# A change to a kernel

A Trainium2 kernel in Tile. Each change is traced through the code before it is run; then its result is given, and at the end why.

## The inputs

From the reference program:

~~~python
D_MODEL = 1024
BATCH = 1
SEQ = 1024
DEPTH = 2
N_MIXERS = 2
N_A_LAYERS = (DEPTH + 1) // 2
N_B_LAYERS = DEPTH // 2
NORM_EPS = 1e-5
D_FF = 4 * D_MODEL
N_MOD = 6
S5_WIDTH = D_MODEL
S5_GROUP = 16
S5_GROUPS = S5_WIDTH // S5_GROUP
S5_STATE = 64
S5_CHUNK = 128
S5_DT_MIN = 0.001
S5_DT_MAX = 0.1
M2_D_INNER = 2 * D_MODEL
M2_HEADDIM = 64
M2_HEADS = M2_D_INNER // M2_HEADDIM
M2_GROUPS = 4
M2_HPG = M2_HEADS // M2_GROUPS
M2_STATE = 128
M2_CONV = 4
M2_CHUNK = 128
M2_CONV_DIM = M2_D_INNER + 2 * M2_GROUPS * M2_STATE
M2_IN_DIM = M2_D_INNER + M2_CONV_DIM + M2_HEADS
M2_DT_MIN = 0.001
M2_DT_MAX = 0.1
kernel_name = 'hybrid_s5_ssd_adaln_trunk'
~~~

The reference program's inputs, by name, type and shape:

~~~text
x: float32 [1, 1024, 1024]
c: float32 [1, 1024]
ada_w: float32 [2, 1024, 6144]
ada_b: float32 [2, 6144]
norm_mix_g: float32 [2, 1024]
norm_mlp_g: float32 [2, 1024]
mlp_w1: float32 [2, 1024, 4096]
mlp_w2: float32 [2, 4096, 1024]
s5_w_in: float32 [1, 1024, 1024]
s5_lambda_re: float32 [1, 64, 64]
s5_lambda_im: float32 [1, 64, 64]
s5_log_dt: float32 [1, 64]
s5_b_re: float32 [1, 64, 64, 16]
s5_b_im: float32 [1, 64, 64, 16]
s5_c_re: float32 [1, 64, 16, 64]
s5_c_im: float32 [1, 64, 16, 64]
s5_d: float32 [1, 1024]
s5_w_glu: float32 [1, 1024, 2048]
s5_b_glu: float32 [1, 2048]
m2_w_in: float32 [1, 1024, 5152]
m2_conv_w: float32 [1, 4, 3072]
m2_conv_b: float32 [1, 3072]
m2_dt_bias: float32 [1, 32]
m2_a_log: float32 [1, 32]
m2_d: float32 [1, 32]
m2_norm_g: float32 [1, 2048]
m2_w_out: float32 [1, 2048, 1024]
final_norm_g: float32 [1024]
~~~

## The kernel

This version passes the check below. Parts that the changes do not touch are left out, as marked.

~~~python
import math
import struct
from contextlib import ExitStack
from types import SimpleNamespace
import concourse.bass as bass
import concourse.tile as tile
from concourse import mybir
from concourse.masks import make_identity
from concourse._compat import with_exitstack
F32 = mybir.dt.float32
F32R = mybir.dt.float32r
I32 = mybir.dt.int32
AF = mybir.ActivationFunctionType
ALU = mybir.AluOpType
PSUM = bass.MemoryType.PSUM
DRAM = bass.MemoryType.DRAM
P = 128
D = 1024
L = 1024
HT = 512
KT = D // P
EARLY = 5
DOWN = "b11", "t3", "t2", "b22", "t1", "t4", "b21"
UPS = 14
EPS = 1e-5
MAGIC = 12582912.0
TWO_PI = 6.283185
C_ADAB = 0
C_GMIX = 96
C_GMLP = 112
C_GFIN = 128
C_BGLU = 136
C_CONVW = 152
C_CONVB = 248
C_D = 272
C_NG = 288
C_N = 304
def bits(v):
    return struct.unpack("I", struct.pack("f", v))[0]
def unbits(v):
    return struct.unpack("f", struct.pack("I", v))[0]
def half_of(half):
    return slice(half * HT, half * HT + HT)
def blk(i, n=P):
    return slice(i * n, i * n + n)
def psum(K):
    K.turn += 1
    i = K.turn % (6 if K.wide else 4)
    if i >= 4:
        return K.pw.tile([P, 512], F32, tag="pw", name="pd")
    return (K.ps if i < 2 or not K.psb else K.psb).tile([P, 512], F32, tag="ps", name="pd")
def psw(K):
    return K.pw.tile([P, 512], F32, tag="pw", name="pm")
def tmp(K, name):
    return K.tmp.tile([P, 512], F32, tag="t", bufs=6, name=name)
def split(K, hi, lo, src):
    K.nc.scalar.copy(hi, src)
    K.nc.vector.tensor_tensor(lo, src, hi.bitcast(F32), op=ALU.subtract)
def unit(K, src, n=1024):
    return unit_of(K, unit_raw(K, src, n), n)
def unit_raw(K, src, n=1024):
    raw = K.raw.tile([P, 1024], F32, tag="raw", name="raw")[:, 0:n]
    K.nc.sync.dma_start(raw, src)
    return raw
def unit_of(K, raw, n=1024):
    K.wturn = (K.wturn + 1) % len(K.wring)
    wt = K.wring[K.wturn]
    hi = wt.tile([P, 1024], F32R, tag="whi", name="whi")[:, 0:n]
    lo = wt.tile([P, 1024], F32R, tag="wlo", name="wlo")[:, 0:n]
    split(K, hi, lo, raw)
    return hi, lo
def unit_ring(K, *pools):
    K.wring, K.wturn = list(pools), -1
def mm3(K, ps, terms, start=True, stop=True, more=False):
    n = len(terms)
    for i, (wh, wl, xh, xl) in enumerate(terms):
        K.nc.tensor.matmul(ps, wh, xh, start=start and i == 0, stop=False, skip_group_check=more)
        K.nc.tensor.matmul(ps, wh, xl, start=False, stop=False, skip_group_check=more)
        K.nc.tensor.matmul(ps, wl, xh, start=False, stop=stop and i == n - 1, skip_group_check=more)
def project(K, u, h, half, p=None, ks=range(KT)):
    p = p or psum(K)
    wh, wl = u
    terms = [(wh[:, blk(k)], wl[:, blk(k)], *h[k][half]) for k in ks]
    mm3(K, p, terms, ks[0] == 0, ks[-1] == KT - 1)
    return p
def rsqrt(K, y, v):
    V = K.nc.vector
    n = v.shape[1]
    i = K.tmp.tile([P, n], I32, tag="rsi", name="rsi")
    t = K.tmp.tile([P, n], F32, tag="rst", name="rst")
# ... lines 91 to 98 left out
def pss(K):
    return K.pss.tile([P, 512], F32, tag="pss", name="pn")
def spread(K, y, bank=pss):
    pb = bank(K)
    for j in range(4):
        K.nc.tensor.matmul(pb[:, blk(j)], y[:, j:j + 1].to_broadcast([P, P]), K.ident, start=True, stop=True)
    return pb
def rstd_half(K, xs, bank=pss, between=lambda: None):
    nc = K.nc
    ss = tmp(K, "ss")
    for k, xa in enumerate(xs):
        if k == 0:
            nc.scalar.activation(ss, xa, AF.Square)
        else:
            sq = tmp(K, "sq")
            nc.scalar.activation(sq, xa, AF.Square)
            nc.vector.tensor_tensor(ss, ss, sq, op=ALU.add)
    pt = pss(K)
    for j in range(4):
        nc.tensor.matmul(pt[:, j:j + 1], ss[:, blk(j)], K.ones, start=True, stop=True)
    v = K.tmp.tile([P, 4], F32, tag="rsv", name="rsv")
    nc.vector.tensor_scalar(v, pt[:, 0:4], 1.0 / D, EPS, op0=ALU.mult, op1=ALU.add)
    y = K.tmp.tile([P, 4], F32, tag="rsy", name="rsy")
    rsqrt(K, y, v)
    between()
    return spread(K, y, bank)
def rstd_first(K, x, load):
    nc = K.nc
    pr = [psw(K), psw(K)]
    for k in range(KT):
        load(k)
        for f in range(2):
            sq = tmp(K, "sq")
            nc.scalar.activation(sq, x[k][f], AF.Square)
            nc.tensor.matmul(pr[f][0:1], K.ones, sq, start=k == 0, stop=k == KT - 1)
    pt = columns(K, pr, 8)
    v = K.tmp.tile([P, 8], F32, tag="rfv", name="rfv")
    nc.vector.tensor_scalar(v, pt[:, 0:8], 1.0 / D, EPS, op0=ALU.mult, op1=ALU.add)
    y = K.tmp.tile([P, 8], F32, tag="rfy", name="rfy")
    rsqrt(K, y, v)
    return [spread(K, y[:, f * 4:f * 4 + 4], psw) for f in range(2)]
def norm_steps(K, x, half, each, bank, order):
    nc = K.nc
    ss = K.br.tile([P, HT], F32, tag="ss", name="ss", bufs=1)
    for n, k in enumerate(order):
        if n == 0:
            nc.scalar.activation(ss, x[k][half], AF.Square)
        else:
            sq = tmp(K, "sq")
            nc.scalar.activation(sq, x[k][half], AF.Square)
            nc.vector.tensor_tensor(ss, ss, sq, op=ALU.add)
        yield
    yield
    pt = bank(K)
    for j in range(4):
        nc.tensor.matmul(pt[:, j:j + 1], ss[:, blk(j)], K.ones, start=True, stop=True)
    v = K.tmp.tile([P, 4], F32, tag="rsv", name="rsv")
    nc.vector.tensor_scalar(v, pt[:, 0:4], 1.0 / D, EPS, op0=ALU.mult, op1=ALU.add)
    y = K.tmp.tile([P, 4], F32, tag="rsy", name="rsy")
    rsqrt(K, y, v)
# ... lines 159 to 164 left out
def norm_tile(K, x, h, pb, G, sh):
    t = tmp(K, "nt")
    K.nc.vector.scalar_tensor_tensor(t, x, G, pb, op0=ALU.mult, op1=ALU.mult)
    shift_split(K, t, h, sh)
def shift_split(K, t, h, sh):
    hi, lo = h
    K.nc.scalar.activation(hi, t, AF.Identity, bias=sh)
    K.nc.vector.scalar_tensor_tensor(lo, t, sh, hi.bitcast(F32), op0=ALU.add, op1=ALU.subtract)
def h_tile(K, k, half, s, dtype=F32R):
    nm = f"h{k}{half}{'hl'[s]}"
    return K.hp.tile([P, HT], dtype, tag=nm, name=nm)
def h_half(K, h, half):
    for k in range(KT):
        h[k][half] = (h_tile(K, k, half, 0), h_tile(K, k, half, 1))
def h_new():
    return [[None, None] for _ in range(KT)]
def x_tiles(pool, order=range(KT)):
    x = h_new()
    for k in order:
        for f in range(2):
            x[k][f] = pool.tile([P, HT], F32, tag=f"x{k}{f}", name=f"x{k}{f}")
    return x
def x_load(K, x, src, ks=range(KT)):
    for k in ks:
        for f in range(2):
            K.nc.sync.dma_start(x[k][f], src[k, :, half_of(f)])
def together(main, other, ratio):
    for _ in main:
        for _ in range(ratio):
            next(other, None)
def drain(gen):
    for _ in gen:
        pass
def mod_rows(K, pool, c):
    nc = K.nc
    t = K.raw.tile([P, 1024], F32, tag="raw", name="craw")
    nc.sync.dma_start(t, c.to_broadcast([P, D]))
    K.cond = pool.tile([P, D], F32, name="cond")
    nc.scalar.activation(K.cond, t, AF.Tanh, scale=0.5)
    nc.vector.scalar_tensor_tensor(K.cond, K.cond, 1.0, t, op0=ALU.add, op1=ALU.mult)
def mod_setup(K):
    nc = K.nc
    cc, tc = K.tmp.tile([P, 8], F32, tag="cc", name="cc"), K.tmp.tile([P, 8], F32, tag="ct", name="ct")
    nc.sync.dma_start(cc, K.io.ccol)
    nc.scalar.activation(tc, cc, AF.Tanh, scale=0.5)
    K.condc = K.const.tile([P, 8], F32, name="condc")
    nc.vector.scalar_tensor_tensor(K.condc, tc, 1.0, cc, op0=ALU.add, op1=ALU.mult)
    K.mod = K.const.tile([P, 96], F32, name="mod")
    K.G = K.const.tile([P, 32], F32, name="G")
def mod_block(K, ada, i, j):
    nc = K.nc
    o = i * 48 + j * 8
    acc = K.tmp.tile([P, 8], F32, tag="macc", name="macc")
    for k in range(8):
        mod_dot(K, ada[i, j * 8 + k], acc[:, k:k + 1])
        if k < 7:
            yield
    m = K.mod[:, o:o + 8]
    nc.vector.scalar_tensor_tensor(
        m, acc, 0.5, K.cst[:, C_ADAB + o:C_ADAB + o + 8], op0=ALU.mult, op1=ALU.add
    )
    if j in (1, 4):
        s = i * 2 + (j == 4)
        g0 = (C_GMLP if j == 4 else C_GMIX) + i * 8
        nc.vector.scalar_tensor_tensor(
            K.G[:, s * 8:s * 8 + 8], m, 1.0, K.cst[:, g0:g0 + 8], op0=ALU.add, op1=ALU.mult
        )
    yield
def mod_dot(K, w, acc):
    pool, bufs = (K.adap, 2) if K.adap else (K.raw, 4)
    r = pool.tile([P, 1024], F32, tag="ada" if K.adap else "raw", name="ada", bufs=bufs)
    K.nc.sync.dma_start(r, w)
    K.nc.vector.scalar_tensor_tensor(r, r, 1.0, K.cond, op0=ALU.mult, op1=ALU.mult, accum_out=acc)
def columns(K, rows, n):
    nc = K.nc
    row = K.wt.tile([P, 1024], F32, tag="whi", name="row")
    for f, r in enumerate(rows):
        nc.scalar.copy(row[0:1, half_of(f)], r[0:1])
    pt = pss(K)
    for j in range(n):
        nc.tensor.matmul(pt[:, j:j + 1], row[0:1, blk(j)], K.ones[0:1], start=True, stop=True)
    return pt
def mod_shift(K, w):
    nc = K.nc
    rows = [psum(K), psum(K)]
    for k in range(KT):
        r = K.raw.tile([P, 1024], F32, tag="raw", name="ada")
        nc.sync.dma_start(r, w[k])
        for f in range(2):
            nc.tensor.matmul(
                rows[f][0:1], K.condc[:, k:k + 1], r[:, half_of(f)], start=k == 0, stop=k == KT - 1
            )
        yield
    pt = columns(K, rows, 8)
    nc.vector.scalar_tensor_tensor(
        K.mod[:, 0:8], pt[:, 0:8], 0.5, K.cst[:, C_ADAB:C_ADAB + 8], op0=ALU.mult, op1=ALU.add
    )
def mod_gate(K, ada, k):
    V = K.nc.vector
    acc = K.tmp.tile([P, 1], F32, tag="mac1", name="mac1")
    mod_dot(K, ada[0, 16 + k], acc)
    m = K.mod[:, 16 + k:17 + k]
    V.scalar_tensor_tensor(m, acc, 0.5, K.cst[:, C_ADAB + 16 + k:C_ADAB + 17 + k], op0=ALU.mult, op1=ALU.add)
    V.tensor_scalar(K.g1h[:, k:k + 1], m, 0.5, None, op0=ALU.mult)
def mods(K, ada, i, js):
    for j in js:
        yield from mod_block(K, ada, i, j)
def modv(K, i, j):
    return K.mod[:, i * 48 + j * 8:i * 48 + j * 8 + 8]
def up_save(K, x, half, save):
    for k in range(KT):
        K.nc.gpsimd.dma_start(save[k, :, half_of(half)], x[k][half])
def up_first(K, x, G, sh, save):
    nc, V = K.nc, K.nc.vector
    h = h_new()
    h_half(K, h, 0)
    up_save(K, x, 0, save)
    pb = rstd_half(K, [x[k][0] for k in range(KT)])
    for k in range(KT):
        t, (hi, lo) = x[k][0], h[k][0]
        V.scalar_tensor_tensor(t, t, G[:, k:k + 1], pb, op0=ALU.mult, op1=ALU.mult)
        nc.scalar.activation(hi, t, AF.Identity, bias=sh[:, k:k + 1])
        V.scalar_tensor_tensor(lo, t, sh[:, k:k + 1], hi.bitcast(F32), op0=ALU.add, op1=ALU.subtract)
    return SimpleNamespace(b11=[h[k][0] for k in range(4)], b21=[h[4 + k][0] for k in range(4)])
def up_second(K, pan, pool, x, G, sh, save):
    nc, V = K.nc, K.nc.vector
    def panel(nm):
        return [
            tuple(pool.tile([P, HT], F32R, tag=f"{nm}{j}{s}", name=f"{nm}{j}{s}") for s in "hl") for j in range(4)
        ]
# ... lines 295 to 298 left out
    dsh = K.tmp.tile([P, 4], F32, tag="dsh", name="dsh")
# ... lines 300 to 303 left out
    for j in range(4):
# ... lines 305 to 309 left out
        V.scalar_tensor_tensor(t2, t22, sh[:, 4 + j:5 + j], t11, op0=ALU.add, op1=ALU.subtract)
        split(K, *pan.t2[j], t2)
        V.scalar_tensor_tensor(t21, t21, sh[:, 4 + j:5 + j], t2, op0=ALU.add, op1=ALU.subtract)
        yield
    for j in range(4):
        t12, t22 = x[j][1], x[4 + j][1]
        V.scalar_tensor_tensor(t12, t22, dsh[:, j:j + 1], t12, op0=ALU.add, op1=ALU.subtract)
        split(K, *pan.t3[j], t12)
        if j % 2:
            yield
    for j in range(4):
        split(K, *pan.t1[j], x[j][0])
    yield
    for j in range(4):
        split(K, *pan.t4[j], x[4 + j][0])
    yield
    for j in range(4):
        shift_split(K, x[4 + j][1], pan.b22[j], sh[:, 4 + j:5 + j])
    yield
    yield
def of_pair(m):
    i = m // 2 * 4 + m % 2
    return i, i + 2
class Up:
    def __init__(self, K, w1, bscr, sscr, cscr):
        self.K, self.w1, self.bscr, self.sscr, self.cscr = K, w1, bscr, sscr, cscr
    def bank(self, m):
        K = self.K
        return (K.ps if m % 4 < 2 else K.psb).tile([P, 512], F32, tag="ps", name="px")
    def second_bank(self):
        return self.K.pw.tile([P, 512], F32, tag="pw", name="pv")
    def product(self, p, u, o, panel, start):
        w = [a[:, o:o + HT] for a in u]
        mm3(self.K, p, [(w[0][:, blk(j)], w[1][:, blk(j)], *panel[j]) for j in range(4)], start, more=True)
    def held(self, p, name, to=None):
        t = tmp(self.K, name)
        if to is None:
            self.K.nc.scalar.copy(t, p)
        else:
            self.K.nc.vector.tensor_tensor(t, to, p, op=ALU.add)
        return t
    def act(self, t, p=None, on_act=False):
        nc = self.K.nc
        if p is not None:
            nc.vector.tensor_tensor(t, t, p, op=ALU.add)
        if on_act:
            nc.scalar.activation(t, t, AF.Relu)
            nc.scalar.activation(t, t, AF.Square)
        else:
            nc.vector.scalar_tensor_tensor(t, t, 0.0, t, op0=ALU.max, op1=ALU.mult)
        return t
    def put(self, nm, m, t):
        self.K.nc.gpsimd.dma_start(self.bscr[DOWN.index(nm)][m // 2][m % 2], t)
    def minus(self, nm, m, a, b, to=None):
        t = to if to is not None else self.K.to.tile([P, HT], F32, tag="tt", name="tt", bufs=4)
        self.K.nc.vector.tensor_tensor(t, a, b, op=ALU.subtract)
        self.put(nm, m, t)
        return t
    def early(self, m, pan):
        nc = self.K.nc
        u0 = unit(self.K, self.w1[of_pair(m)[0]])
        X, Z = self.bank(m), self.second_bank()
        self.product(X, u0, 0, pan.b11, True)
        s1 = self.held(X, "s1")
        nc.gpsimd.dma_start(self.sscr[m], s1)
        self.product(Z, u0, HT, pan.b21, True)
        nc.gpsimd.dma_start(self.cscr[m], self.act(self.held(Z, "s1z", s1), None, True))
    def rows(self, m, pool, late):
        K, V, g = self.K, self.K.nc.vector, SimpleNamespace()
        r0, r1 = [unit_raw(K, self.w1[i]) for i in of_pair(m)]
        g.u0 = unit_of(K, r0) if late else None
        a22 = pool.tile([P, 1024], F32R, tag="br", name="a22", bufs=2)
# ... lines 382 to 390 left out
    def pair(self, m, g, pan, ahead):
        K = self.K
        X = self.bank(m)
        if g.u0:
# ... lines 395 to 397 left out
            Z = self.second_bank()
# ... lines 399 to 405 left out
        W = self.second_bank()
# ... lines 407 to 429 left out
def mlp_down(K, pool, x, bscr, w2, gate, xscr, mid, extra):
    nc, V = K.nc, K.nc.vector
    held = [h_tile(K, p % 8, 0, p // 8, F32) for p in range(16)]
    A11, A12, A21, A22 = range(4)
    def block(s, a, i):
        return w2[s, i, :, a * 256:a * 256 + 256].rearrange("i p c -> p i c")
    def raw_w(q, s):
        if q == 0:
            for j in range(2):
                d = held[2 * s + j].rearrange("p (i c) -> p i c", i=2)
                nc.sync.dma_start(d, block(s, A11, slice(2 * j, 2 * j + 2)))
            return None
        raws = []
        for a in ((A21,), (A22,), (A12,), (A21, A22), (A22,), (A12,))[q - 1]:
            t = K.raw.tile([P, 1024], F32, tag="raw", name="raw")
            nc.sync.dma_start(t.rearrange("p (i c) -> p i c", i=4), block(s, a, slice(0, 4)))
            raws.append(t)
        return raws
    def raw_b(q, s):
        t = (K.wz, pool)[s // 2 % 2].tile([P, 1024], F32, tag="br", name="br", bufs=2)
        t = t.rearrange("p (a t) -> p a t", a=2)
        nc.sync.dma_start(t, bscr[q][s].rearrange("a p t -> p a t"))
        return t
    def split_w(q, s, raw):
        wt = K.wring[(K.wturn + 1) % len(K.wring)]
# ... lines 455 to 459 left out
        K.wturn = (K.wturn + 1) % len(K.wring)
        hi = wt.tile([P, 1024], F32R, tag="whi", name="whi")
        lo = wt.tile([P, 1024], F32R, tag="wlo", name="wlo")
# ... lines 463 to 469 left out
        return hi, lo
    def split_w3(s, raw):
        for j in range(2):
            c = half_of(j)
            V.tensor_tensor(raw[:, c], raw[:, c], held[2 * s + j], op=ALU.subtract)
    def split_b(s, t):
        b = []
        for j in range(2):
            k = (2 * s + j) % 8
            b.append((h_tile(K, k, 1, 0), h_tile(K, k, 1, 1)))
            split(K, *b[j], t[:, j])
        return b
    steps = [(q, s) for q in range(7) for s in range(8)]
    raws, ready = {}, {}
    def load(n):
        if n < len(steps):
            raws[n] = raw_w(*steps[n]), raw_b(*steps[n])
    def prepare(n):
        if n < len(steps):
            q, s = steps[n]
            w, b = raws.pop(n)
            if q == 3:
                split_w3(s, w[0])
            ready[n] = split_w(q, s, w), split_b(s, b)
    def evacuate(q, i, p):
        def add(m, f):
            V.scalar_tensor_tensor(x[m][f], p, gate[:, m:m + 1], x[m][f], op0=ALU.mult, op1=ALU.add)
        a, b = 2 * i, 2 * i + 1
        for m, f in (
            ((a, 1),), ((b, 0), (b, 1)), ((b, 1),), ((a, 0),), ((b, 0), (a, 0)), ((b, 1),), ((a, 1),)
        )[q]:
            add(m, f)
    def banks(q):
        if q in (0, 6):
            return [(K.ps if i < 2 else K.psb).tile([P, HT], F32, tag="ps", name="py") for i in range(4)]
        if q in (1, 3, 5):
            return [psw(K) if i < 3 else pss(K) for i in range(4)]
# ... lines 507 to 511 left out
    X = None
    back = [(k, 1) for k in range(0, KT, 2)] + [(k, f) for k in range(1, KT, 2) for f in range(2)]
    back += [(k, 0) for k in range(0, KT, 2)]
    for n, (q, s) in enumerate(steps):
# ... lines 516 to 522 left out
        if s == 0:
            X = X if q == 4 or q == 2 else banks(q)
            if q == 0:
                first = X
            if q in (2, 4):
                X = first
# ... lines 529 to 538 left out
        if q == 4 and s == 7:
            norms = mid(0, lambda K: K.ps.tile([P, 512], F32, tag="ps", name="pn"), range(KT))
# ... lines 541 to 550 left out
    drain(norms)
def accumulate(K, us, a, f, m, x, gate, to=None):
    p = psum(K)
    wh, wl = us[m // 2]
    o = (m % 2) * 4
    mm3(K, p, [(wh[:, blk(o + k)], wl[:, blk(o + k)], *a[f, k]) for k in range(4)])
    o = (to or x)[m][f]
    K.nc.vector.scalar_tensor_tensor(o, p, gate[:, m:m + 1], x[m][f], op0=ALU.mult, op1=ALU.add)
def exp_acc(K, pool, x, n, minus_one=False):
    V = K.nc.vector
    def T(nm, dt=F32):
        return pool.tile([P, n], dt, tag=f"ea_{nm}{n}", bufs=1, name=f"ea_{nm}")
# ... lines 563 to 586 left out
def sines(K, out, t, turn, bias, u):
    V = K.nc.vector
    V.tensor_scalar(u, t, turn, MAGIC, op0=ALU.add, op1=ALU.add)
    V.scalar_tensor_tensor(u, u, MAGIC, t, op0=ALU.subtract, op1=ALU.subtract)
    K.nc.scalar.activation(out, u, AF.Sin, bias=bias, scale=-TWO_PI)
def s5_tables(K, keep, pool, Lm):
    nc, V, S = K.nc, K.nc.vector, SimpleNamespace()
    def T(nm, n=64):
        return pool.tile([P, n], F32, name=nm, tag=nm, bufs=1)
    def KT_(nm, n=64):
        return keep.tile([P, n], F32, name=nm, tag=nm, bufs=1)
# ... lines 598 to 625 left out
    mag = pool.tile([P, 64, 9], F32, name="mag", tag="mag", bufs=1)
# ... lines 627 to 632 left out
    it = pool.tile([P, 132], I32, name="iti", tag="iti", bufs=1)
# ... lines 634 to 636 left out
    ph = pool.tile([P, 64, 9], F32, name="ph", tag="ph", bufs=1)
# ... lines 638 to 644 left out
    for nm in "12":
        r = keep.tile([P, 64, 9], F32, name="R" + nm, tag="R" + nm, bufs=1)
        u = pool.tile([P, 64, 9], F32, name="su", tag="su", bufs=1)
# ... lines 648 to 654 left out
    s2, nr, ni = T("s2"), T("nr"), T("ni")
    nc.scalar.activation(s2, rt, AF.Sin, scale=TWO_PI / 2)
    nc.scalar.activation(ni, rt, AF.Sin, scale=TWO_PI)
    V.tensor_tensor(s2, s2, s2, op=ALU.mult)
    V.tensor_tensor(s2, s2, m1, op=ALU.mult)
# ... lines 660 to 677 left out
def s5_front(K, S, pool, outp, m):
    nc, V, io = K.nc, K.nc.vector, K.io
    def TT(o, a, b, op):
        V.tensor_tensor(o, a, b, op=op)
    def T(shape, tag, bufs=1):
        return pool.tile(shape, F32, name=tag, tag=tag, bufs=bufs)
    BC = T([P, 4, 8, 16], "BC", 2)
# ... lines 685 to 695 left out
    def cplx(out, X, Y1, Y2, qs):
        sh = [P, 4, 16, 8]
        t = T(sh, "ct")
        out = out[:, qs]
        TT(out, X[:, 0, qs].unsqueeze(3).to_broadcast(sh), Y1[:, qs].unsqueeze(2).to_broadcast(sh), ALU.mult)
        TT(t, X[:, 1, qs].unsqueeze(3).to_broadcast(sh), Y2[:, qs].unsqueeze(2).to_broadcast(sh), ALU.mult)
        TT(out, out, t, ALU.add)
    R1, R2 = [r[:, gs, :] for r in S.R]
    G = SimpleNamespace()
    G.ET = outp.tile([P, 8, 16, 8], F32, name="ET", tag="ET", bufs=2)
    G.Fa = outp.tile([P, 8, 16, 8], F32, name="Fa", tag="Fa", bufs=3)
    F0 = T([P, 8, 16], "F0")
    nc.scalar.copy(F0[0:64], Cs[0:64, 0])
    nc.scalar.copy(F0[64:128], Cs[64:128, 1])
    dI = T([16, 8, 16], "dI")
    TT(
# ... lines 712 to 716 left out
    kp = K.raw.tile([P, 1024], F32, tag="raw", name="kp")[0:16].rearrange("p (t g h) -> p t g h", t=8, g=8)
    for qd in range(2):
        qs = blk(qd, 4)
        cplx(G.ET, bb, R1[:, :, 7::-1], R2[:, :, 7::-1], qs)
        cplx(G.Fa, Cs, R1[:, :, 1:9], R2[:, :, 1:9], qs)
        pk, p0 = pss(K), pss(K)
        for g in range(4):
            gg = qd * 4 + g
            nc.tensor.matmul(p0[0:16, blk(g, 16)], G.ET[:, gg, :, 7], F0[:, gg], start=True, stop=True)
            nc.tensor.matmul(
                pk[0:16, blk(g)], G.ET[:, gg, :, 7], G.Fa[:, gg].rearrange("p h t -> p (h t)"), start=True, stop=True
            )
        TT(kp[:, 0, qs], dI[:, qs], p0[0:16, 0:64].rearrange("p (g h) -> p g h", g=4), ALU.add)
        pk4 = pk[0:16, :].rearrange("p (g h t) -> p t g h", g=4, t=8)
        nc.scalar.copy(kp[:, 1:8, qs, :], pk4[:, 0:7])
    ks = K.kscr[m % 2]
    row = ks[:, :, 0:1024]
    skew = bass.AP(tensor=row.tensor, offset=row.offset, ap=[[8 * 2048, 16], [2048 + 128, 8], [1, 1024]])
    nc.gpsimd.dma_start(skew, kp.rearrange("p t g h -> p (t g h)").unsqueeze(1).to_broadcast([16, 8, 1024]))
    return G
def s5_back(K, S, G, pool, outp, m):
    nc, V = K.nc, K.nc.vector
    def T(shape, tag, bufs=1):
        return pool.tile(shape, F32, name=tag, tag=tag, bufs=bufs)
    def O(shape, tag, bufs=2):
        return outp.tile(shape, F32, name=tag, tag=tag, bufs=bufs)
    M = T([P, 1024], "M")
    nc.gpsimd.dma_start(M, K.kscr[m % 2][:, :, 0:1024].rearrange("h s x -> (h s) x"))
    G.M = O([P, 8, 16, 8], "Mp")
    nc.scalar.copy(G.M, M.rearrange("p (t g h) -> p g h t", t=8, g=8))
    G.Fb = O([P, 8, 16, 8], "Fb")
    nc.gpsimd.dma_start(G.Fb[0:64], G.Fa[64:128])
    nc.gpsimd.dma_start(G.Fb[64:128], G.Fa[0:64])
    G.E = O([P, 8, 192], "E")
    for qd in range(2):
        qs = blk(qd, 4)
        pe = pss(K)
        for g in range(4):
            nc.tensor.transpose(pe[:, blk(g)], G.ET[:, qd * 4 + g].rearrange("p h s -> p (h s)"), K.ident)
        pe3 = pe.rearrange("p (g s) -> p g s", g=4)
        nc.scalar.copy(G.E[:, qs, 0:128], pe3)
        nc.scalar.copy(G.E[:, qs, 128:192], pe3[:, :, 0:64])
    t, u = T([P, 8, 128], "tph"), T([P, 8, 128], "su")
    for g in range(8):
        nc.scalar.activation(t[:, g, :], S.iota[:, 0:128], AF.Identity, scale=S.phi[:, m * 8 + g:m * 8 + g + 1])
    V.tensor_scalar(u, t, MAGIC, None, op0=ALU.add)
    V.scalar_tensor_tensor(u, u, MAGIC, t, op0=ALU.subtract, op1=ALU.subtract)
    nc.scalar.activation(t, u, AF.Abs)
    G.co, G.si = [], []
    for qd in range(2):
        qs = blk(qd, 4)
        co, si = O([P, 4, 128], "co", 3), O([P, 4, 128], "si", 3)
        nc.scalar.activation(si, u[:, qs], AF.Sin, scale=S.nsgn)
        nc.scalar.activation(co, t[:, qs], AF.Sin, scale=-TWO_PI, bias=S.quarter)
        G.co.append(co)
        G.si.append(si)
def s5_uproj(K, h, w):
    nc = K.nc
    ahead = unit(K, w[0])
    for m in range(KT):
        u = ahead
        if m < KT - 1:
            ahead = unit(K, w[m + 1])
        us = K.raw.tile([P, 1024], F32, tag="raw", name="us").rearrange("p (s c) -> p s c", s=8)
        for f in range(2):
            p = project(K, u, h, f)
            nc.scalar.copy(us[:, :, blk(f, 64)], p.rearrange("p (c s) -> p s c", s=8))
            if f == 0:
                yield
        nc.scalar.dma_start(K.uscr[m], us)
        yield
def s5_main(K, S, G, outp, m):
    nc, V = K.nc, K.nc.vector
    def TT(o, a, b, op):
        V.tensor_tensor(o, a, b, op=op)
    def quad(t):
        return t.rearrange("p (g c) -> p g c", g=4)
    U = outp.tile([P, 8, 128], F32, tag="U", name="U", bufs=2)
    nc.sync.dma_start(U, K.uscr[m].rearrange("(g h) s c -> (h s) g c", h=16))
    for qd in range(2):
        g0 = m * 8 + qd * 4
        qs = blk(qd, 4)
        p1, p2 = psw(K), psw(K)
        for g in range(4):
            gg = qd * 4 + g
            nc.tensor.matmul(p1[:, blk(g)], G.E[:, gg, 0:128], U[:, gg, :], start=True, stop=True)
            nc.tensor.matmul(p2[:, blk(g)], G.E[:, gg, 64:192], U[:, gg, :], start=True, stop=True)
        qa, qb = quad(tmp(K, "qa")), quad(tmp(K, "qb"))
        TT(qa, quad(p1), G.co[qd], ALU.mult)
        TT(qb, quad(p2), G.si[qd], ALU.mult)
        TT(qa, qa, qb, ALU.add)
        for g in range(4):
            V.tensor_tensor_scan(
                qb[:, g, :], S.rho[:, g0 + g:g0 + g + 1].to_broadcast([P, 128]), qa[:, g, :], 0.0,
                op0=ALU.mult, op1=ALU.add,
            )
        r1, r2 = qa, qb
        TT(r1, qb, G.co[qd], ALU.mult)
        TT(r2, qb, G.si[qd], ALU.mult)
        py = psw(K)
        for g in range(4):
            gg = qd * 4 + g
            o = py[:, blk(g)]
            later = py[:, g * P + 1:g * P + P]
            nc.tensor.matmul(o, G.M[:, gg].rearrange("p h t -> p (h t)"), U[:, gg, :], start=True, stop=False)
            for F, r in ((G.Fa, r1), (G.Fb, r2)):
                nc.tensor.matmul(
                    later, F[:, gg].rearrange("p h t -> p (h t)"), r[:, g, 0:127], start=False, stop=F is G.Fb
                )
        gy = tmp(K, "gy")
# ... lines 827 to 829 left out
def s5_gather(K, g, m):
    nc, V = K.nc, K.nc.vector
    t = K.raw.tile([P, 1024], F32, tag="raw", name="gfm").rearrange("p (t c) -> p t c", t=8)
    nc.sync.dma_start(t, K.gscr[m].rearrange("g h t c -> (g h) t c"))
    for f in range(2):
        g[m][f] = (h_tile(K, m, f, 0), h_tile(K, m, f, 1))
        hi, lo = [a.rearrange("p (c t) -> p t c", t=8) for a in g[m][f]]
        src = t[:, :, blk(f, 64)]
        nc.scalar.copy(hi, src)
        V.tensor_tensor(lo, src, hi.bitcast(F32), op=ALU.subtract)
def glu_units(K, w, m):
    return [unit(K, w[i]) for i in (m, 8 + m)]
def glu(K, x, src, g, w, us, begun, ada, mid):
    nc, V = K.nc, K.nc.vector
    bg = K.cst[:, C_BGLU:C_BGLU + 16]
    for mg in range(4):
        for i in range(2):
            mod_gate(K, ada, 2 * mg + i)
            x_load(K, x, src, [2 * mg + i])
        for f, i in sorted(((f, i) for i in range(2) for f in range(2)), key=lambda t: t[mg < 3]):
            m = 2 * mg + i
            pv, pg = begun[f] if m == 0 else (None, None)
            ks = range(EARLY if m == 0 else 0, KT)
            pv = project(K, us[2 * i], g, f, pv, ks)
            pg = project(K, us[2 * i + 1], g, f, pg, ks)
            t, y = tmp(K, "gt"), tmp(K, "gv")
            nc.scalar.activation(t, pg, AF.Tanh, bias=K.bgh[:, m:m + 1], scale=0.5)
            V.tensor_scalar(t, t, 1.0, K.g1h[:, m:m + 1], op0=ALU.add, op1=ALU.mult)
            V.scalar_tensor_tensor(y, pv, bg[:, m:m + 1], t, op0=ALU.add, op1=ALU.mult)
            V.tensor_tensor(x[m][f], x[m][f], y, op=ALU.add)
            if mg == 3 and i == 1:
                mid(f)
        if mg == 2:
            K.wturn = -1
        if mg < 3:
            us = glu_units(K, w, 2 * mg + 2) + glu_units(K, w, 2 * mg + 3)
        yield
def ssd_setup(K, keep, pool, h):
    nc, V, S, io = K.nc, K.nc.vector, SimpleNamespace(), K.io
    def TT(o, a, b, op):
        V.tensor_tensor(o, a, b, op=op)
    def T(nm, sh=(P, 256), dt=F32):
        return pool.tile(list(sh), dt, name=nm, tag=nm, bufs=1)
    def KP(nm, sh=(P, 256)):
        return keep.tile(list(sh), F32, name=nm, tag=nm, bufs=1)
# ... lines 875 to 880 left out
    V.memset(ones, 1.0)
    wh, wl = unit(K, io.w_dt, 256)
    al = T("al", (P, 32))
    nc.sync.dma_start(al, io.a_log.to_broadcast([P, 32]))
# ... lines 885 to 887 left out
    for f in range(2):
        p = psum(K)
        mm3(K, p[0:32], [(wh[:, blk(k, 32)], wl[:, blk(k, 32)], *h[k][f]) for k in range(KT)])
        nc.scalar.activation(dtf[:, half_of(f)], p[0:32], AF.Identity, bias=db)
        if f == 0:
            yield
    pt = psum(K)
    for c in range(8):
        nc.tensor.transpose(pt[:, blk(c, 32)], dtf[:, blk(c)], K.ident[0:32, 0:32])
    v, na = T("v"), T("na")
    V.tensor_copy(v, pt[:, 0:256])
    V.tensor_scalar(na, v, -1.0, None, op0=ALU.mult)
    TT(na, na, v, ALU.min)
# ... lines 901 to 934 left out
    rows = T("rows")
# ... lines 936 to 939 left out
def ssd_proj(K, pool, h, g):
    nc, V, io = K.nc, K.nc.vector, K.io
    def start(i):
        cr = pool.tile([P, 3 + L], F32, tag="cr", name="cr", bufs=2)
        acc = pool.tile([P, L], F32, tag="cacc", name="cacc", bufs=2)
        V.memset(cr[:, 0:3], 0.0)
        return i, unit(K, io.w_xbc[i]), cr, acc
    def half(t, f):
        i, u, cr, acc = t
        p = project(K, u, h, f)
        nc.scalar.copy(cr[:, 3 + f * HT:3 + f * HT + HT], p)
        nc.scalar.activation(acc[:, half_of(f)], p, AF.Identity, scale=K.cw[:, i, 3:4], bias=K.cb[:, i:i + 1])
    order = [16 + g, 20 + g] + [g * 4 + j for j in range(4)]
    begun = [start(i) for i in order[0:2]] if g == 0 else []
# ... lines 954 to 984 left out
def ssd_group(K, S, pool, g):
    nc, V = K.nc, K.nc.vector
    dcol = K.cst[:, C_D:C_D + 16]
    def TT(o, a, b, op):
        V.tensor_tensor(o, a, b, op=op)
    def T(nm, sh, bufs=1):
        return pool.tile(sh, F32, name=nm, tag=nm, bufs=bufs)
    prev = None
    for c in range(8):
# ... lines 994 to 1001 left out
        nc.sync.dma_start(xs, K.xscr[gj, :, tk].rearrange("j p t -> p j t"))
        px, pb = psw(K), psw(K)
        for j in range(4):
            nc.tensor.transpose(px[:, blk(j)], xs[:, j, :], K.ident)
        nc.tensor.transpose(pb[:, 0:128], bc[:, 0, :], K.ident)
        nc.tensor.matmul(pb[:, 128:256], bc[:, 0, :], bc[:, 1, :], start=True, stop=True)
        bt, cm = T("bt", [P, P]), T("cm", [P, P])
        nc.scalar.copy(bt, pb[:, 0:128])
        TT(cm, pb[:, 128:256], S.tri, ALU.mult)
        Lm = T("L", [P, 8, P], 2)
        for r in range(8):
            if r < K.nact:
                nc.scalar.activation(Lm[:, r, :], cb[:, r, :], AF.Relu, bias=S.cs[:, c0 + r:c0 + r + 1], scale=-1.0)
            else:
                V.tensor_scalar(Lm[:, r, :], cb[:, r, :], S.ncs[:, c0 + r:c0 + r + 1], 0.0, op0=ALU.add, op1=ALU.min)
        if K.nact:
            nc.scalar.activation(Lm[:, 0:K.nact, :], Lm[:, 0:K.nact, :], AF.Exp, scale=-1.0)
        if K.nact < 8:
            nc.scalar.activation(Lm[:, K.nact:8, :], Lm[:, K.nact:8, :], AF.Exp)
        TT(Lm, Lm, cm.unsqueeze(1).to_broadcast([P, 8, P]), ALU.mult)
        px3 = px.rearrange("p (r q) -> p r q", r=8)
# ... lines 1023 to 1026 left out
        yield
        py = psw(K)
        for r in range(8):
            o = (r % 2) * 64
            nc.tensor.matmul(py[o:o + 64, blk(r // 2)], xdt[:, r, :], Lm[:, r, :], start=True, stop=True)
        y = T("y", [P, 4, P], 1)
        for j in range(4):
# ... lines 1034 to 1036 left out
        if c > 0:
            ec = T("ec", [P, 4, P])
            nc.scalar.activation(ec[0:64], cb[0:64, 0:8:2, :], AF.Exp)
            nc.scalar.activation(ec[64:128], cb[64:128, 1:8:2, :], AF.Exp)
            po = psw(K)
            for j in range(4):
                nc.tensor.matmul(po[:, blk(j)], prev[:, blk(j)], bc[:, 1, :], start=True, stop=True)
            TT(ec, ec, po.rearrange("p (j t) -> p j t", j=4), ALU.mult)
            TT(y, y, ec, ALU.add)
# ... lines 1046 to 1050 left out
        nc.scalar.activation(sq, yz.rearrange("p j t -> p (j t)"), AF.Square)
        pq = psw(K)
        TT(sq[:, 0:256], sq[:, 0:256], sq[:, 256:512], ALU.add)
        TT(sq[:, 0:128], sq[:, 0:128], sq[:, 128:256], ALU.add)
        nc.tensor.matmul(pq[:, 0:1], sq[:, 0:128], K.ones, start=True, stop=True)
        V.tensor_copy(K.ssq[:, g * 8 + c:g * 8 + c + 1], pq[:, 0:1])
        if c < 7:
            pst = psw(K)
            nc.tensor.matmul(pst, bt, dx.rearrange("p r q -> p (r q)"), start=True, stop=True)
            new = T("st", [P, 512], 2)
            if c == 0:
                nc.scalar.copy(new, pst)
            else:
                TT(
                    new.rearrange("p (r q) -> p r q", r=8), prev.rearrange("p (r q) -> p r q", r=8),
# ... lines 1066 to 1070 left out
def ssd_out(K, x, src, gate, x1, mid):
    nc, V = K.nc, K.nc.vector
    ng = K.cst[:, C_NG:C_NG + 16]
    def begin(g):
        if g == 3:
            K.wturn = -1
        us = [unit(K, K.io.w_out[g * 4 + i]) for i in range(4)]
        v = K.tmp.tile([P, 8], F32, tag="ov", name="ov")
        y = K.tmp.tile([P, 8], F32, tag="oy", name="oy")
        V.tensor_scalar(v, K.ssq[:, blk(g, 8)], 1.0 / 512, 4 * EPS, op0=ALU.mult, op1=ALU.add)
        rsqrt(K, y, v)
        return g, us, y, {}
    def rows(t, f):
        g, _, y, _ = t
        pb = spread(K, y[:, f * 4:f * 4 + 4])
        for j in range(4):
            yr = tmp(K, "yr")
            nc.sync.dma_start(yr, K.yscr[g * 4 + j, :, half_of(f)])
            V.scalar_tensor_tensor(yr, yr, ng[:, g * 4 + j:g * 4 + j + 1], pb, op0=ALU.mult, op1=ALU.mult)
            yield j, yr
    def half(t, f, it=None):
        for j, yr in it or rows(t, f):
            t[3][f, j] = (h_tile(K, j, f, 0), h_tile(K, j, f, 1))
            split(K, *t[3][f, j], yr)
    t = begin(0)
    ahead = list(rows(t, 0))
    yield
    half(t, 0, ahead)
    half(t, 1)
    for g in range(4):
        _, us, _, a = t
        for f in range(2):
            for m in range(KT):
                if g == 0 and m == 0:
                    for k in range(KT):
                        nc.sync.dma_start(x[k][f], src[k, :, half_of(f)])
                if m % 2 == 0:
                    yield g, f, m
                accumulate(K, us, a, f, m, x, gate, x1 if g == 3 else None)
            if g == 3:
                mid(f)
            elif f == 0:
                yield g, f, KT
                t = begin(g + 1)
                half(t, 0)
            else:
                half(t, 1)
@with_exitstack
def trunk(ctx: ExitStack, tc: tile.TileContext, io, out):
    nc = tc.nc
    K = SimpleNamespace(nc=nc, tc=tc, io=io, turn=-1, psb=None, wide=False, adap=None, nact=7)
    def perm(name, **kw):
        return ctx.enter_context(tc.tile_pool(name=name, **kw))
    K.const = perm("const", bufs=1)
    K.tmp = perm("tmp", bufs=2)
    K.raw = perm("raw", bufs=4)
    K.wt = perm("wt", bufs=2)
    unit_ring(K, K.wt)
    K.pw = perm("pw", bufs=3, space=PSUM)
    K.hp = perm("hp", bufs=1)
    dr = perm("dr", bufs=1, space=DRAM)
    def scr(name, shape):
        return dr.tile(shape, F32, name=name)
    K.uscr = scr("uscr", [8, P, 8, 128])
    K.kscr = [scr(f"kscr{i}", [16, 8, 2048]) for i in range(2)]
    K.gscr = scr("gscr", [8, 8, 16, 8, 128])
    K.csr = scr("csr", [256, P])
    K.xscr = scr("xscr", [24, P, L])
    K.zscr = scr("zscr", [16, P, L])
    K.yscr = scr("yscr", [16, P, L])
    K.rscr = scr("rscr", [8, P, L])
    K.bscr = [[[scr(f"b{i}{q}{s}", [2, P, HT]) for s in range(8)] for q in range(7)] for i in range(2)]
    K.cscr = scr("cscr", [UPS, P, HT])
    K.sscr = scr("sscr", [UPS, P, HT])
    K.hscr = [scr(f"hscr{i}", [8, P, L]) for i in range(2)]
    def right(name, n=1):
        return tc.alloc_tile_pool(name=name, bufs=n, side="right", reuse_waits="tile")
    def banks(name, n):
        return tc.alloc_tile_pool(name=name, bufs=n, space=PSUM, reuse_waits="tile")
    def left(name, n=1):
        return tc.alloc_tile_pool(name=name, bufs=n, reuse_waits="tile")
    def mlp(i, x, xa, up, pan, gate, mid, cond=None, mods=(), gates=()):
        mods, gates = iter(mods), iter(gates)
        K.wz = right("wz" + str(i), 2)
        unit_ring(K, K.wt, K.wt, K.wy, K.wz, K.wz)
        for t in ("whi", "wlo"):
            K.wz.tile([P, 1024], F32R, tag=t, name=t, bufs=2)
        rows = up.rows(0, K.wz, False)
        K.to = right("to" + str(i))
        for m in range(16):
            ahead = []
            up.pair(m, rows, pan, lambda: m < 15 and ahead.append(up.rows(m + 1, K.wz, m + 1 >= UPS)))
            rows = ahead and ahead[0]
            if m >= 4:
                next(gates, None)
        K.to.release()
        K.tp.release()
        xl = left("xl" + str(i))
        x = x_tiles(xl)
        K.br = right("br" + str(i))
        K.adap = K.br if cond else None
        mlp_down(
            K, K.br, x, K.bscr[i], io.w2[i], gate, K.hscr[i], lambda *a: mid(x, *a), lambda: next(mods, None)
        )
        drain(mods)
        K.adap = None
        K.br.release()
        K.wz.release()
        xl.release()
    K.cst = K.const.tile([P, C_N], F32, name="cst")
    nc.sync.dma_start(K.cst, io.cst)
    mod_setup(K)
    K.ident = K.const.tile([P, P], F32, name="ident")
    make_identity(nc, K.ident)
    K.ones = K.const.tile([P, 1], F32, name="ones")
    nc.vector.memset(K.ones, 1.0)
    K.g1h = K.const.tile([P, 8], F32, name="g1h")
    K.bgh = K.const.tile([P, 8], F32, name="bgh")
    nc.vector.tensor_scalar(K.bgh, K.cst[:, C_BGLU + 8:C_BGLU + 16], 0.5, None, op0=ALU.mult)
    conv = K.const.tile([P, 120], F32, name="conv")
    nc.vector.tensor_scalar(conv, K.cst[:, C_CONVW:C_CONVW + 120], 0.5, None, op0=ALU.mult)
    K.cw = conv[:, 0:96].rearrange("p (i t) -> p i t", t=4)
    K.cb = conv[:, 96:120]
    K.ssq = K.const.tile([P, 32], F32, name="ssq")
    K.wide = False
    K.ps, K.pss = banks("ps", 2), banks("pss5", 3)
    keep5 = tc.alloc_tile_pool(name="keep5", bufs=1, reuse_waits="tile")
    xp = right("x0")
    mod_rows(K, xp, io.c)
    x0 = [xp.tile([P, 1024], F32, tag=f"x0{k}", name=f"x0{k}") for k in range(KT)]
    x = [[t[:, half_of(f)] for f in range(2)] for t in x0]
    t5 = right("tab5")
    Lm = t5.tile([P, 3, 64], F32, name="lam", tag="lam", bufs=1)
    nc.sync.dma_start(Lm, io.lam.rearrange("a p g -> p a g"))
    pb = rstd_first(K, x, lambda k: nc.sync.dma_start(x0[k], io.x[k]))
    shift, scale = mod_shift(K, io.ada0), mod_block(K, io.ada, 0, 1)
    for k in range(KT):
        next(scale)
        if k >= 4:
            next(shift)
    drain(shift)
    h = h_new()
    for f in range(2):
        h_half(K, h, f)
        for k in range(KT):
            nc.vector.scalar_tensor_tensor(x[k][f], x[k][f], K.G[:, k:k + 1], pb[f], op0=ALU.mult, op1=ALU.mult)
        for k in range(KT):
            shift_split(K, x[k][f], h[k][f], K.mod[:, k:k + 1])
    S = s5_tables(K, keep5, t5, Lm)
    t5.release()
    xp.release()
    gen5 = right("gen5")
    main5 = right("main5")
    g = h_new()
    up = s5_uproj(K, h, io.s5_w_in)
    G = {}
    def front(m):
        if m < 8:
            G[m] = s5_front(K, S, gen5, main5, m)
    def back(m):
        if m < 8:
            s5_back(K, S, G[m], gen5, main5, m)
    next(up)
    next(up)
    z = tmp(K, "kz")[:, 0:448]
    nc.vector.memset(z, 0.0)
    for ks in K.kscr:
        before = ks[:, :, 0:896].rearrange("h s (r x) -> (h s) r x", r=2)
        nc.sync.dma_start(before, z.unsqueeze(1).to_broadcast([P, 2, 448]))
    front(0)
    back(0)
    next(up)
    next(up)
    front(1)
    for m in range(8):
        mn = s5_main(K, S, G[m], main5, m)
        next(mn)
        next(up, None)
        drain(mn)
        back(m + 1)
        front(m + 2)
        next(up, None)
        if m == 6:
            us = glu_units(K, io.s5_w_glu, 0)
    K.pss.release()
    K.psb, K.pss = banks("psb", 2), banks("pss", 1)
    for k in range(EARLY):
        s5_gather(K, g, k)
    begun = [[project(K, u, g, f, ks=range(EARLY)) for u in us] for f in range(2)]
    for p in (main5, gen5, keep5):
        p.release()
    K.wy, K.wx = left("wy"), left("wx0", 2)
    unit_ring(K, K.wt, K.wt, K.wx, K.wx, K.wy)
    K.wturn = 1
    us += glu_units(K, io.s5_w_glu, 1)
    for m in range(EARLY, KT):
        s5_gather(K, g, m)
    cond = right("cond")
    mod_rows(K, cond, io.c)
    K.wide = True
    xa = right("xa0")
    x = x_tiles(xa, range(KT - 1, -1, -1))
    mod0 = mods(K, io.ada, 0, (3, 4))
    def entry(i, x, G, sh):
        up = Up(K, io.w1[i], K.bscr[i], K.sscr, K.cscr)
        def mid(f):
            if f == 0:
                up.pan = up_first(K, x, G, sh, K.hscr[i])
            else:
                K.wx.release()
                K.tp = left("tp" + str(i))
                unit_ring(K, K.wt, K.wt, K.wy)
                m = 0
                for _ in up_second(K, up.pan, K.tp, x, G, sh, K.hscr[i]):
                    up.early(m, up.pan)
                    m += 1
                assert m == UPS
        return up, mid
    up, mid = entry(0, x, K.G[:, 8:16], modv(K, 0, 3))
    for _ in glu(K, x, io.x, g, io.s5_w_glu, us, begun, io.ada, mid):
        for _ in range(6):
            next(mod0, None)
    drain(mod0)
    xa.release()
    mod1 = mods(K, io.ada, 1, (0, 1, 2, 3, 4, 5))
    gate0 = mods(K, io.ada, 0, (5,))
    h1 = h_new()
    def mid(x, f, bank, order):
        G, sh = K.G[:, 16:24], modv(K, 1, 0)
        def each(k, pb):
            h1[k][f] = (h_tile(K, k, f, 0), h_tile(K, k, f, 1))
            norm_tile(K, x[k][f], h1[k][f], pb, G[:, k:k + 1], sh[:, k:k + 1])
            nc.gpsimd.dma_start(K.rscr[k, :, half_of(f)], x[k][f])
        return norm_steps(K, x, f, each, bank, order)
    mlp(0, x, xa, up, up.pan, modv(K, 0, 5), mid, True, mod1, gate0)
    cond.release()
    K.wx = left("wx1", 2)
    unit_ring(K, K.wt, K.wt, K.wx, K.wx, K.wy)
    K.wide = False
    h = h1
    keep1 = right("keep1")
    cp = right("conv")
    pr = ssd_proj(K, cp, h, 0)
    t1 = right("tab1")
    setup = ssd_setup(K, keep1, t1, h)
    next(pr)
    next(setup)
    for _ in range(4):
        next(pr)
    S = next(setup)
    for _ in range(8):
        next(pr)
    drain(setup)
    t1.release()
    sp = right("ssd")
    def upto(pr, n):
        for left in pr:
            if left <= n:
                return
    upto(pr, 1)
    group = ssd_group(K, S, sp, 0)
    next(group)
    drain(pr)
    x, x1 = h_new(), h_new()
    h_mix = h
    up, mid = entry(1, x1, K.G[:, 24:32], modv(K, 1, 3))
    outs = ssd_out(K, x, K.rscr, modv(K, 1, 2), x1, mid)
    for gr in range(1, 4):
# ... lines 1339 to 1341 left out
        group = ssd_group(K, S, sp, gr)
        next(group)
        if gr == 3:
            next(outs)
        drain(pr)
    for m in range(KT):
        x[m][:] = [h_tile(K, 4 + m % 4, f, m // 4, F32) for f in range(2)]
# ... lines 1349 to 1359 left out
    K.wide = True
    xa = right("xa1")
    for row, tiles in zip(x1, x_tiles(xa)):
# ... lines 1363 to 1365 left out
    def final(x, f, bank, order):
        def each(k, pb):
            t = tmp(K, "ot")
            gf = K.cst[:, C_GFIN + k:C_GFIN + k + 1]
            nc.vector.scalar_tensor_tensor(t, x[k][f], gf, pb, op0=ALU.mult, op1=ALU.mult)
            nc.sync.dma_start(out[k, :, half_of(f)], t)
        return norm_steps(K, x, f, each, bank, order)
# ... lines 1373 to 1375 left out
def layout(i):
    import numpy as np
    def units(w):
        m = w.shape[1] // P
        return w.reshape(KT, P, m, P).transpose(2, 1, 0, 3).reshape(m, P, 1024)
    def pairs(w):
        n = w.shape[0] // 512
        return w.reshape(n, 4, P, 4, 2, P).transpose(0, 3, 2, 4, 1, 5).reshape(n, 4, P, 1024)
    def cols(v):
        return v.reshape(-1, P).T
    def both(a):
        return np.concatenate([a, a], axis=0)
    def states(re, im):
        o = np.stack([both(re.transpose(1, 0, 2)), both(im.transpose(1, 0, 2))], 1)
        return o.reshape(P, 2, 8, 8, 16).transpose(2, 0, 1, 3, 4)
# ... lines 1391 to 1425 left out
def kernel(**inputs):
# ... lines 1427 to 1431 left out
    io = SimpleNamespace()
    for name, a in arrays.items():
        setattr(io, name, nc.dram_tensor(f"in_{name}", a.shape, mybir.dt.from_np(a.dtype), kind="ExternalInput").ap())
    out = nc.dram_tensor("out", (KT, P, L), F32, kind="ExternalOutput").ap()
# ... lines 1436 to 1440 left out
~~~

## The check

Each version is built for the chip and then run in the instruction-level simulator with its race detector on. The run must end, and the outputs must be finite and agree with the reference within bounds. A version can fail by a data race, a semaphore race, a deadlock, NaN or inf, wrong values, a read of memory that it has not written, or a refusal by the build. The simulator fills memory that was never written with NaN and refuses most reads of bytes that still belong to an earlier tile. Tile gives a tile its slot at its first write; tiles of one tag take their slots in the order in which the code first writes them, while other ready work may be reordered; a deadlock over slots is found when the kernel is built.

## Change 1, to the kernel above

~~~diff
--- before.py
+++ after.py
@@ -231,7 +231,7 @@
         )
     yield
 def mod_dot(K, w, acc):
-    pool, bufs = (K.adap, 2) if K.adap else (K.raw, 4)
+    pool, bufs = (K.adap, K.nada) if K.adap else (K.raw, 4)
     r = pool.tile([P, 1024], F32, tag="ada" if K.adap else "raw", name="ada", bufs=bufs)
     K.nc.sync.dma_start(r, w)
     K.nc.vector.scalar_tensor_tensor(r, r, 1.0, K.cond, op0=ALU.mult, op1=ALU.mult, accum_out=acc)
@@ -246,9 +246,9 @@
     return pt
 def mod_shift(K, w):
     nc = K.nc
-    rows = [psum(K), psum(K)]
+    rows = [pss(K), pss(K)]
     for k in range(KT):
-        r = K.raw.tile([P, 1024], F32, tag="raw", name="ada")
+        r = K.adap.tile([P, 1024], F32, tag="ada", name="ada", bufs=6)
         nc.sync.dma_start(r, w[k])
         for f in range(2):
             nc.tensor.matmul(
@@ -770,18 +770,34 @@
         nc.scalar.activation(co, t[:, qs], AF.Sin, scale=-TWO_PI, bias=S.quarter)
         G.co.append(co)
         G.si.append(si)
-def s5_uproj(K, h, w):
+def s5_uproj(K, h, w, shift):
     nc = K.nc
-    ahead = unit(K, w[0])
+    cu = K.const.tile([P, 8], F32, name="cu")
+    def column(m, raw):
+        pt = psw(K)
+        for k in range(KT):
+            nc.tensor.matmul(pt[:, 0:1], raw[:, blk(k)], K.mod[:, k:k + 1], start=k == 0, stop=k == KT - 1)
+        nc.vector.tensor_copy(cu[:, m:m + 1], pt[:, 0:1])
+    def out(m, f, us, p):
+        nc.scalar.activation(
+            us[:, :, blk(f, 64)], p.rearrange("p (c s) -> p s c", s=8), AF.Identity, bias=cu[:, m:m + 1]
+        )
+    units = {m: unit(K, w[m]) for m in range(2)}
+    begun = [project(K, units[m], h, 0) for m in range(2)]
+    drain(shift)
+    for m in range(2):
+        column(m, unit_raw(K, w[m]))
+    yield
     for m in range(KT):
-        u = ahead
-        if m < KT - 1:
-            ahead = unit(K, w[m + 1])
         us = K.raw.tile([P, 1024], F32, tag="raw", name="us").rearrange("p (s c) -> p s c", s=8)
         for f in range(2):
-            p = project(K, u, h, f)
-            nc.scalar.copy(us[:, :, blk(f, 64)], p.rearrange("p (c s) -> p s c", s=8))
+            p = begun[m] if m < 2 and f == 0 else project(K, units[m], h, f)
+            out(m, f, us, p)
             if f == 0:
+                if 0 < m < KT - 1:
+                    raw = unit_raw(K, w[m + 1])
+                    column(m + 1, raw)
+                    units[m + 1] = unit_of(K, raw)
                 yield
         nc.scalar.dma_start(K.uscr[m], us)
         yield
@@ -1118,7 +1134,7 @@
 @with_exitstack
 def trunk(ctx: ExitStack, tc: tile.TileContext, io, out):
     nc = tc.nc
-    K = SimpleNamespace(nc=nc, tc=tc, io=io, turn=-1, psb=None, wide=False, adap=None, nact=7)
+    K = SimpleNamespace(nc=nc, tc=tc, io=io, turn=-1, psb=None, wide=False, adap=None, nada=2, nact=7)
     def perm(name, **kw):
         return ctx.enter_context(tc.tile_pool(name=name, **kw))
     K.const = perm("const", bufs=1)
@@ -1202,27 +1218,25 @@
     t5 = right("tab5")
     Lm = t5.tile([P, 3, 64], F32, name="lam", tag="lam", bufs=1)
     nc.sync.dma_start(Lm, io.lam.rearrange("a p g -> p a g"))
+    K.adap, K.nada = right("md"), 6
     pb = rstd_first(K, x, lambda k: nc.sync.dma_start(x0[k], io.x[k]))
-    shift, scale = mod_shift(K, io.ada0), mod_block(K, io.ada, 0, 1)
-    for k in range(KT):
-        next(scale)
-        if k >= 4:
-            next(shift)
-    drain(shift)
+    drain(mod_block(K, io.ada, 0, 1))
     h = h_new()
+    up = s5_uproj(K, h, io.s5_w_in, mod_shift(K, io.ada0))
     for f in range(2):
         h_half(K, h, f)
         for k in range(KT):
             nc.vector.scalar_tensor_tensor(x[k][f], x[k][f], K.G[:, k:k + 1], pb[f], op0=ALU.mult, op1=ALU.mult)
-        for k in range(KT):
-            shift_split(K, x[k][f], h[k][f], K.mod[:, k:k + 1])
+            split(K, *h[k][f], x[k][f])
+        next(up)
     S = s5_tables(K, keep5, t5, Lm)
+    K.adap.release()
+    K.adap, K.nada = None, 2
     t5.release()
     xp.release()
     gen5 = right("gen5")
     main5 = right("main5")
     g = h_new()
-    up = s5_uproj(K, h, io.s5_w_in)
     G = {}
     def front(m):
         if m < 8:
~~~

### Trace

1. The hunks, in order.
   - `mod_dot`: `bufs` for tag "ada" becomes `K.nada` when `K.adap` is set.
   - `mod_shift`: its two row accumulators move from `psum(K)` to `pss(K)`. Its weight rows move from `K.raw` to `K.adap`, tag "ada", bufs 6.
   - `s5_uproj`: takes `shift`, adds `cu` [128, 8] in `K.const`, `column` (bank from `psw`) and `out` (Identity with bias `cu`). It holds two units and two begun projections, drains `shift`, then yields.
   - `trunk` namespace: `nada=2`.
   - `trunk` S5 entry: pool "md" on the right side. `mod_block` is drained alone, `up` is built early and stepped inside the f loop, `shift_split` becomes `split`, "md" is released before `t5`, and the old `up = s5_uproj(...)` goes.

2. `mod_dot` and "md". Does tag "ada" get one consistent count? `mod_block` uses `K.nada` = 6 and `mod_shift` writes `bufs=6`; they agree. After `K.adap, K.nada = None, 2` the later MLP path sees 2, as before. The stack order on the right is x0, tab5, md, released as md, tab5, x0, which is last in, first out. The growth is 6 × 4096 = 24 KiB. The full total needs `s5_tables`, which is partly left out, so it cannot be formed.

3. Algebra. Before, h = x·G·r + shift and u = Wᵀh. Now h = x·G·r, and `cu[:, m]` is the sum over k of `raw[:, blk(k)]`ᵀ @ `K.mod[:, k:k+1]`, which is Wᵀshift for output block m. `raw` is the unsplit F32 unit whose partitions are the contraction index, the same layout `project` uses. `out` adds it per partition, and p has output channels on partitions. The values agree in intent. `bias=cu[:, m:m + 1]` is a [128, 1] SBUF pointer, legal on ScalarE. `K.mod[:, 0:8]` is written by `mod_shift` before `column` reads it, because `drain(shift)` stands first.

4. PSUM counts. `pw` has 3 banks, `ps` 2 and `pss5` 3, in total 8. `mod_shift` holds two `pss` banks and `columns` takes a third for `pt`, so 3 of 3 suffice. The `pss` tile in `rstd_first` is finished before that. In `pw`, `pr` uses two, then the `spread` pair pb[0] and pb[1] follow. During the first `next(up)`, pb[1] is still to be read for f=1, so one or two banks serve the two `column` calls in turn. Each `column` bank is freed by its `tensor_copy`, so this closes.

5. Banks of `psum`. `K.turn` starts at -1 and `K.wide` is False, so i = turn % 4. `K.psb` is None, so `(K.ps if i < 2 or not K.psb else K.psb)` always gives `K.ps`, with 2 banks under tag "ps". `mod_shift` no longer uses `psum`. Hence `begun = [project(K, units[m], h, 0) for m in range(2)]` occupies both banks. Their only readers are `out(0, 0, ...)` and `out(1, 0, ...)`, both of which read `cu`.

6. Weight slots. At this time `unit_ring(K, K.wt)` is in force, so the ring has one entry, and `K.wt = perm("wt", bufs=2)`. Tag "whi" has two slots.
   - Tiles of "whi" in write order: the `row` of `rstd_first` (freed after its eight matmuls), then `units[0]` hi, then `units[1]` hi.
   - Next is `drain(shift)`. Its end calls `columns(K, rows, 8)`, which executes `row = K.wt.tile([P, 1024], F32, tag="whi", name="row")` and writes it by `nc.scalar.copy(row[0:1, half_of(f)], r[0:1])`. That is a third live tile under a two-slot tag.

7. Question: can `units[0]` or `units[1]` be released before that `row` is written? Both have later readers. For m = 0, f = 1 the loop runs `p = begun[m] if m < 2 and f == 0 else project(K, units[m], h, f)`, so `units[0]` is read by `project(K, units[0], h, 1)`. Likewise `units[1]` is read at m = 1, f = 1. Each hi tile is released only after its last accessor.

8. Question: could the scheduler run `project(K, units[0], h, 1)` early, since it may reorder ready work? Its data, h for f = 1, come from x, G and pb[1] and do not need `shift`. It does need an output bank: the third "ps" tile. By step 5 both banks hold `begun[0]` and `begun[1]`. `begun[0]` is freed by `out(0, 0, us, p)`, which reads `cu[:, 0:1]`. That value comes from `column(0, ...)`, which reads `K.mod[:, 0:8]`, which is written from `pt` of `columns`, which reads `row`.
   The chain is therefore:
   - `row` waits for a "whi" slot.
   - The slot waits for `project(units[0], h, 1)`.
   - That projection waits for a "ps" bank.
   - The bank waits for `out(0, 0)`.
   - `out(0, 0)` waits for `cu[:, 0]`, hence for `K.mod`.
   - `K.mod` waits for `row`.

   The chain closes on itself. Releasing through `units[1]` is no different: its f = 1 projection comes later and needs a "ps" bank too.

9. Did the earlier code avoid this? There `mod_shift` was drained before `s5_uproj` called its first `unit`, so `row` took a "whi" slot with no live unit holding both. The reordering into `s5_uproj` is exactly what places two held units around `columns`. The `raw` tag with 4 slots is not in the cycle: the begun units' raws are freed by their splits, and `unit_raw` for `column` needs only raw slots.

10. The rest. In the loop, for m = 1 the unit for m = 2 is made at f = 0, before the f = 1 read of `units[1]`. `units[0]` is finished by then, so two slots suffice. `units[2]` and `units[3]` follow the same pattern up to m = 6, where `units[7]` is made. `cu[:, m + 1]` is written at trip m, before trip m + 1 reads it. The generator's yield count also holds: one new yield plus one early step are consumed by the two `next(up)` calls in the f loop, and the later calls use `next(up, None)` near the end.

11. Weighing: the cycle of step 8 rests on printed lines alone (`K.wt` bufs 2, `K.ps` 2 banks, `psb=None`, the order in `s5_uproj`), and no schedule escapes it. The only rival is the unformed SBUF total with its 24 KiB growth, which nothing shows to be exceeded. The forecast is a deadlock over slots, found when the kernel is built.

Verdict before the run: it deadlocks (chance of passing: 3 in 100).

### Result

The version deadlocked.

~~~text
DeadlockException: Deadlock detected!
Tile dI_999 (needed by I-1000, InstTensorTensor from kernel.py::681) is waiting for a slot of tag 'dI' (without tag= or offset=, a tile's tag is its name) of pool 'gen5' (bufs=1); all of that tag's slots are held by dI_825.
Tile row_516 (needed by I-517, InstTensorCopy from kernel.py::242) is waiting for a slot of tag 'whi' of pool 'wt' (bufs=2); all of that tag's slots are held by whi_422, whi_428.
Tile pd_759 (needed by I-760, InstMatmult from kernel.py::77) is waiting for a slot of tag 'ps' of pool 'ps' (bufs=2); all of that tag's slots are held by pd_432, pd_457.
Tile F0_996 (needed by I-997, InstTensorCopy from kernel.py::708) is waiting for a slot of tag 'F0' (without tag= or offset=, a tile's tag is its name) of pool 'gen5' (bufs=1); all of that tag's slots are held by F0_822.
Tile BC_1439 (needed by I-1440, InstDMACopy from kernel.py::685) is waiting for a slot of tag 'BC' (without tag= or offset=, a tile's tag is its name) of pool 'gen5' (bufs=2); all of that tag's slots are held by BC_1189, BC_982.
Tile tph_1418 (needed by I-1420, InstActivation from kernel.py::761) is waiting for a slot of tag 'tph' (without tag= or offset=, a tile's tag is its name) of pool 'gen5' (bufs=1); all of that tag's slots are held by tph_1168.
Tile si_1186 (needed by I-1187, InstActivation from kernel.py::769) is waiting for a slot of tag 'si' (without tag= or offset=, a tile's tag is its name) of pool 'main5' (bufs=3); all of that tag's slots are held by si_1182, si_905, si_909.
Tile co_1185 (needed by I-1188, InstActivation from kernel.py::770) is waiting for a slot of tag 'co' (without tag= or offset=, a tile's tag is its name) of pool 'main5' (bufs=3); all of that tag's slots are held by co_1181, co_904, co_908.
[cut]
~~~

## Trying a fix

Steps 6 to 8 found this. The message's `row_516` line shows `whi_422` and `whi_428`, the two begun units, holding both "whi" slots of `wt`; its `pd_759` line shows `pd_432` and `pd_457`, the `begun` banks, holding both "ps" slots. `row` needs a slot outside that tag.

~~~diff
--- before.py
+++ after.py
@@ -238,5 +238,5 @@
 def columns(K, rows, n):
     nc = K.nc
-    row = K.wt.tile([P, 1024], F32, tag="whi", name="row")
+    row = K.adap.tile([P, 1024], F32, tag="ada", name="row", bufs=K.nada)
     for f, r in enumerate(rows):
         nc.scalar.copy(row[0:1, half_of(f)], r[0:1])
~~~

Both printed calls of `columns` run while "md" is live, and its six "ada" slots are freed by `mod_dot` and the shift matmuls, which need no projection. `K.mod` can then be written, `cu` follows, and the `begun` banks drain. The tag keeps its size and count, so the patch adds no SBUF. The remaining risks are a caller of `columns` in left-out lines and a second fault in the regrouped projections that the deadlock hid; the counts of "raw", "pw" and `pss` close. Chance of passing: 87 in 100.

The patched version passed the check.

The run confirms that moving `row` off "whi" breaks the cycle and that it hid no second fault that the check finds; the patched version was not run on a chip. The patch cures the fault for the check and keeps the change. It adds an order: the first "ada" loads of `mod_block` now come after the first write of the `row` of `rstd_first`. `K.raw`, with four slots, is another place for `row` by the slot counts.

## Why change 1 failed

The rule that decides the case is that a tag has `bufs` slots and its tiles are first written in code order, so a tile that finds all the slots held waits until the last access of one holder has run. The order comes from the check's text, and the message shows the count of slots. Before the change, `mod_shift` was drained before `s5_uproj` made its first unit, so `row` found a "whi" slot that no waiting projection held.

On a chip. The build stops while the instructions are being ordered, so no program exists and nothing reaches a chip.

The trace in hindsight. Steps 6 to 8 decided it, and the message bears out both waits and their holders.

Step 10 is loose in "the later calls use `next(up, None)` near the end": after the f loop come four plain `next(up)` calls, two before `z` is made and two after `front(0)` and `back(0)`, and `next(up, None)` is used inside the `for m in range(8)` loop from its first trip, two calls in each trip.

Step 2 left the SBUF total open because `s5_tables` is partly left out. The patched version keeps "md" at six slots and passed, which settles that it fits.

To carry over. When a scratch tile shares a tag with long-lived operands, and a change makes its producer run while those operands are held, count the tag's live tiles at that point. Then follow what must happen before each holder is released, through PSUM banks as well as slots.
